# SBUF buffer layout, tile-to-row mapping, and load/store scheduling of a hand-synchronised GELU-gate kernel

A Trainium2 kernel in Tile, reviewed for correctness before it was run.

## The reference

~~~python
import numpy as np
from scipy.special import erf
def setup_inputs():
    batch, seq, dim = (32, 512, 2048)
    return {'x': np.random.randn(batch, seq, dim).astype(np.float32)}
def reference(x: np.ndarray) -> np.ndarray:
    half_dim = x.shape[-1] // 2
    x1, x2 = (x[..., :half_dim].copy(), x[..., half_dim:].copy())
    gelu_x1 = 0.5 * x1 * (1 + erf(x1 / np.sqrt(2)))
    return (gelu_x1 * x2).astype(np.float32)
import numpy as _np_drawn
_drawn = setup_inputs
def setup_inputs():
    _np_drawn.random.seed(182683824)
    return _drawn()
~~~

## The kernel before

This version passed the check below.

~~~python
from contextlib import ExitStack
import concourse.bass as bass
import concourse.tile as tile
from concourse import bass_utils, mybir
from concourse._compat import with_exitstack
GELU = mybir.ActivationFunctionType.Gelu
@with_exitstack
def kernel_body(
    ctx: ExitStack,
    tc: tile.TileContext,
    x: bass.AP,
    out: bass.AP,
):
    nc = tc.nc
    P = nc.NUM_PARTITIONS
    x_flat = x.flatten_outer_dims()
    out_flat = out.flatten_outer_dims()
    n_rows, dim = x_flat.shape
    half = dim // 2
    R = 8
    x_t = x_flat.rearrange("(n p r) d -> n p r d", p=P, r=R)
    o_t = out_flat.rearrange("(n p r) d -> n p r d", p=P, r=R)
    n_tiles = x_t.shape[0]
    x_bufs = [nc.alloc_sbuf_tensor(f"x{k}_tile", [P, R, dim], x.dtype) for k in range(2)]
    o_bufs = [nc.alloc_sbuf_tensor(f"o{k}_tile", [P, R, half], out.dtype) for k in range(2)]
    first = [nc.alloc_semaphore(f"first{j}") for j in range(2)]
    ready = [nc.alloc_semaphore(f"ready{k}") for k in range(2)]
    gelu_done = nc.alloc_semaphore("gelu_done")
    mul_done = nc.alloc_semaphore("mul_done")
    tail_stored = nc.alloc_semaphore("tail_stored")
    opened = nc.alloc_semaphore("opened")
    scrap = nc.alloc_sbuf_tensor("scrap_tile", [8, 128], x.dtype)
    n = {sem.name: 0 for sem in [*first, *ready, gelu_done, mul_done, tail_stored, opened]}
    def counted(ins, sem, by):
        ins.then_inc(sem, by)
        n[sem.name] += by
    def load(i, rows, sem):
        ins = nc.sync.dma_start(out=x_bufs[i % 2][:, rows, :], in_=x_t[i][:, rows, :])
        counted(ins, sem, 16)
        return ins
    def store(queue, i, rows, sem):
        queue.wait_ge(mul_done, n[mul_done.name])
        counted(
            queue.dma_start(out=o_t[i][:, rows, :], in_=o_bufs[i % 2][:, rows, :]), sem, 16
        )
    opening = nc.scalar.dma_start(out=scrap[:, :], in_=x_t[0][:8, 0, :128])
    counted(opening, opened, 16)
    for ins in (
        opening,
        load(0, slice(0, 4), first[0]),
        load(0, slice(4, 8), first[1]),
        load(1, slice(0, 8), ready[1]),
    ):
        tc.no_tile_sem_insts.add(ins.ins.name)
    tc.close()
    tc.compile()
    for i in range(n_tiles):
        k = i % 2
        last = i == n_tiles - 1
        pieces = i == 0 or last
        steps = ((0, 2), (2, 4), (4, 8)) if pieces else ((0, 5), (5, 8))
        for lo, hi in steps:
            rows = slice(lo, hi)
            if i == 0 and lo % 4 == 0:
                nc.scalar.wait_ge(first[lo // 4], 16)
            elif lo == 0:
                nc.scalar.wait_ge(ready[k], n[ready[k].name])
            counted(
                nc.scalar.activation(
                    out=o_bufs[k][:, rows, :], in_=x_bufs[k][:, rows, :half], func=GELU
                ),
                gelu_done,
                1,
            )
            nc.vector.wait_ge(gelu_done, n[gelu_done.name])
            counted(
                nc.vector.tensor_mul(
                    out=o_bufs[k][:, rows, :],
                    in0=o_bufs[k][:, rows, :],
                    in1=x_bufs[k][:, rows, half:],
                ),
                mul_done,
                1,
            )
            if pieces and hi % 4 == 0:
                if last:
                    store(nc.sync, i, slice(hi - 4, hi), tail_stored)
                else:
                    store(nc.scalar, i, slice(hi - 4, hi), ready[k])
        if not pieces:
            if i == n_tiles - 2:
                store(nc.sync, i, slice(0, R), tail_stored)
            else:
                store(nc.scalar, i, slice(0, R), ready[k])
        if i + 2 < n_tiles:
            nc.sync.wait_ge(mul_done, n[mul_done.name])
            load(i + 2, slice(0, R), ready[k])
    nc.scalar.wait_ge(opened, 16)
    nc.scalar.drain()
    for sem in (*first, *ready, opened):
        nc.scalar.sem_clear(sem)
    nc.vector.drain()
    nc.vector.sem_clear(gelu_done)
    nc.sync.sem_clear(mul_done)
    nc.sync.wait_ge(tail_stored, n[tail_stored.name]).then_inc(
        tail_stored, -n[tail_stored.name]
    )
_INS = ['x']
_OUTS = [((32, 512, 1024), 'float32')]
def kernel(**inputs):
    import numpy as _np
    import concourse.bacc as _bacc
    import concourse.tile as _tile
    from concourse import mybir as _mybir
    from concourse.bass_utils import run_bass_kernel_spmd as _run
    nc = _bacc.Bacc("TRN2", target_bir_lowering=False, num_devices=1)
    arrays, args = {}, []
    for name in _INS:
        a = _np.ascontiguousarray(inputs[name])
        if a.dtype.kind in "iu":
            a = a.astype(_np.int64)
        arrays[f"in_{name}_dram"] = a
        args.append(nc.dram_tensor(f"in_{name}_dram", a.shape, _mybir.dt.from_np(a.dtype), kind="ExternalInput").ap())
    for i, (shape, dtype) in enumerate(_OUTS):
        dt = _mybir.dt.from_np(_np.dtype(dtype))
        args.append(nc.dram_tensor(f"out_{i}_dram", shape, dt, kind="ExternalOutput").ap())
    with _tile.TileContext(nc) as tc:
        kernel_body(tc, *args)
    r = _run(nc, [arrays], core_ids=[0])
    got = tuple(r.results[0][f"out_{i}_dram"] for i in range(len(_OUTS)))
    return got[0]
~~~

## The change

The change replaces separate input and output buffers with three 64 KiB-per-partition buffers in which products are packed over consumed input. An even tile's product fills the front half of its own buffer, and the following odd tile's product fills the back half of that same buffer. Tiles 2 to 13 then leave as pairs in one 8 MiB store with 64 KiB contiguous per partition. A third buffer also lets tile 2 be loaded up front, and later even tiles are loaded as soon as their buffer's stores have landed.

~~~diff
--- before.py
+++ after.py
@@ -17,15 +17,27 @@
     out_flat = out.flatten_outer_dims()
     n_rows, dim = x_flat.shape
     half = dim // 2
     R = 8
-    x_t = x_flat.rearrange("(n p r) d -> n p r d", p=P, r=R)
-    o_t = out_flat.rearrange("(n p r) d -> n p r d", p=P, r=R)
-    n_tiles = x_t.shape[0]
-    x_bufs = [nc.alloc_sbuf_tensor(f"x{k}_tile", [P, R, dim], x.dtype) for k in range(2)]
-    o_bufs = [nc.alloc_sbuf_tensor(f"o{k}_tile", [P, R, half], out.dtype) for k in range(2)]
+    n_tiles = n_rows // (P * R)
+    PAIRED = range(2, n_tiles - 2)
+    def rows_of(flat, i):
+        if i in PAIRED:
+            first = (i - i % 2) * P * R
+            block = flat[first : first + 2 * P * R, :]
+            return block.rearrange("(p r) d -> p r d", p=P)[:, (i % 2) * R : (i % 2 + 1) * R, :]
+        return flat[i * P * R : (i + 1) * P * R, :].rearrange("(p r) d -> p r d", p=P)
+    bufs = [nc.alloc_sbuf_tensor(f"m{k}_tile", [P, 2 * R, half], x.dtype) for k in range(3)]
+    def buf_of(i):
+        return 1 if i % 2 else i % 4
+    def x_rows(i, lo, hi, part):
+        pairs = bufs[buf_of(i)][:, 2 * lo : 2 * hi, :].rearrange("p (r two) d -> p r two d", two=2)
+        return pairs[:, :, part, :]
+    def out_rows(i, lo, hi):
+        at = (i % 2) * R
+        return bufs[buf_of(i - i % 2)][:, at + lo : at + hi, :]
     first = [nc.alloc_semaphore(f"first{j}") for j in range(2)]
-    ready = [nc.alloc_semaphore(f"ready{k}") for k in range(2)]
+    ready = [nc.alloc_semaphore(f"ready{k}") for k in range(3)]
     gelu_done = nc.alloc_semaphore("gelu_done")
     mul_done = nc.alloc_semaphore("mul_done")
     tail_stored = nc.alloc_semaphore("tail_stored")
     opened = nc.alloc_semaphore("opened")
@@ -33,69 +45,82 @@
     n = {sem.name: 0 for sem in [*first, *ready, gelu_done, mul_done, tail_stored, opened]}
     def counted(ins, sem, by):
         ins.then_inc(sem, by)
         n[sem.name] += by
-    def load(i, rows, sem):
-        ins = nc.sync.dma_start(out=x_bufs[i % 2][:, rows, :], in_=x_t[i][:, rows, :])
+    def load(i, lo, hi, sem):
+        pairs = bufs[buf_of(i)][:, 2 * lo : 2 * hi, :].rearrange("p (r two) d -> p r (two d)", two=2)
+        ins = nc.sync.dma_start(out=pairs, in_=rows_of(x_flat, i)[:, lo:hi, :])
         counted(ins, sem, 16)
         return ins
-    def store(queue, i, rows, sem):
+    def store(queue, i, lo, hi, sem):
         queue.wait_ge(mul_done, n[mul_done.name])
         counted(
-            queue.dma_start(out=o_t[i][:, rows, :], in_=o_bufs[i % 2][:, rows, :]), sem, 16
+            queue.dma_start(out=rows_of(out_flat, i)[:, lo:hi, :], in_=out_rows(i, lo, hi)),
+            sem,
+            16,
         )
-    opening = nc.scalar.dma_start(out=scrap[:, :], in_=x_t[0][:8, 0, :128])
+    def store_pair(queue, i, sem):
+        queue.wait_ge(mul_done, n[mul_done.name])
+        base = (i - 1) * P * R
+        both = out_flat[base : base + 2 * P * R, :].rearrange("(p r) d -> p r d", p=P)
+        counted(queue.dma_start(out=both, in_=bufs[buf_of(i - 1)][:, :, :]), sem, 16)
+    opening = nc.scalar.dma_start(out=scrap[:, :], in_=x_flat[:8, :128])
     counted(opening, opened, 16)
     for ins in (
         opening,
-        load(0, slice(0, 4), first[0]),
-        load(0, slice(4, 8), first[1]),
-        load(1, slice(0, 8), ready[1]),
+        load(0, 0, 4, first[0]),
+        load(0, 4, 8, first[1]),
+        load(1, 0, 8, ready[1]),
+        load(2, 0, 8, ready[2]),
     ):
         tc.no_tile_sem_insts.add(ins.ins.name)
     tc.close()
     tc.compile()
     for i in range(n_tiles):
-        k = i % 2
+        k = buf_of(i)
         last = i == n_tiles - 1
         pieces = i == 0 or last
         steps = ((0, 2), (2, 4), (4, 8)) if pieces else ((0, 5), (5, 8))
         for lo, hi in steps:
-            rows = slice(lo, hi)
             if i == 0 and lo % 4 == 0:
                 nc.scalar.wait_ge(first[lo // 4], 16)
             elif lo == 0:
                 nc.scalar.wait_ge(ready[k], n[ready[k].name])
             counted(
-                nc.scalar.activation(
-                    out=o_bufs[k][:, rows, :], in_=x_bufs[k][:, rows, :half], func=GELU
-                ),
+                nc.scalar.activation(out=x_rows(i, lo, hi, 0), in_=x_rows(i, lo, hi, 0), func=GELU),
                 gelu_done,
                 1,
             )
+            if n[mul_done.name]:
+                nc.vector.wait_ge(mul_done, n[mul_done.name])
             nc.vector.wait_ge(gelu_done, n[gelu_done.name])
             counted(
                 nc.vector.tensor_mul(
-                    out=o_bufs[k][:, rows, :],
-                    in0=o_bufs[k][:, rows, :],
-                    in1=x_bufs[k][:, rows, half:],
+                    out=out_rows(i, lo, hi),
+                    in0=x_rows(i, lo, hi, 0),
+                    in1=x_rows(i, lo, hi, 1),
                 ),
                 mul_done,
                 1,
             )
             if pieces and hi % 4 == 0:
                 if last:
-                    store(nc.sync, i, slice(hi - 4, hi), tail_stored)
+                    store(nc.sync, i, hi - 4, hi, tail_stored)
                 else:
-                    store(nc.scalar, i, slice(hi - 4, hi), ready[k])
-        if not pieces:
-            if i == n_tiles - 2:
-                store(nc.sync, i, slice(0, R), tail_stored)
-            else:
-                store(nc.scalar, i, slice(0, R), ready[k])
-        if i + 2 < n_tiles:
+                    store(nc.scalar, i, hi - 4, hi, ready[0])
+        if i == n_tiles - 2:
+            store(nc.sync, i, 0, R, tail_stored)
+        elif i == 1:
+            store(nc.scalar, i, 0, R, ready[0])
+        elif i % 2 and i in PAIRED:
+            store_pair(nc.scalar, i, ready[buf_of(i - 1)] if i + 3 < n_tiles else tail_stored)
+        if i % 2 and i + 2 < n_tiles:
             nc.sync.wait_ge(mul_done, n[mul_done.name])
-            load(i + 2, slice(0, R), ready[k])
+            load(i + 2, 0, R, ready[1])
+            if i + 3 < n_tiles:
+                a = buf_of(i + 3)
+                nc.sync.wait_ge(ready[a], n[ready[a].name])
+                load(i + 3, 0, R, ready[a])
     nc.scalar.wait_ge(opened, 16)
     nc.scalar.drain()
     for sem in (*first, *ready, opened):
         nc.scalar.sem_clear(sem)
~~~

## The check

The check is the build for the chip, then a run in the instruction-level simulator with its race detector on. The run must end, and the outputs must be finite and agree with the reference within bounds. The ways it can end:

A. it passes
B. a data race: two accesses to the same memory (SBUF, PSUM or DRAM) that nothing orders, a PSUM bank conflict among them
C. a semaphore race: a wait that different increments can meet, or an increment or clear that is not ordered with a wait and can change what the wait sees
D. deadlock or hang: instructions wait on each other for ever, whether the build finds the cycle, the simulator stops, or the run times out
E. NaN or inf turns up in an output or on the way
F. wrong values: finite, but they differ from the reference by more than the check allows
G. a read of memory that was never written or still holds another tile's data, or an access out of bounds
H. the build refuses the kernel: no space, an operand or instruction that the hardware rules do not allow, or a check of the builder such as low-precision accumulation
I. the chip stops the program with an error

## The review, before the run

There are 16384 rows, P·R = 1024 and 16 tiles, so `PAIRED` covers tiles 2 to 13. `buf_of` gives buffer 1 to odd tiles, buffer 0 to tiles 0, 4, 8, 12 and buffer 2 to tiles 2, 6, 10, 14.

**Packing inside one multiply (least trusted).** For an even tile, `tensor_mul` reads slots 2r and 2r+1 and writes slot r of the same buffer.
- For rows 0–4 the output is slots 0–4 and the inputs are slots 0–9, a partial overlap.
- Slot s is written at row s and was read at row s//2 ≤ s, so an ascending stream never overwrites unread input.
- The skill's VectorE page says `tensor_tensor` has no two-port mode and fp32 runs at 1×, so the split-half order that breaks overlapping copies cannot occur. A simulator that reads whole operands first gives the same values.

**Across multiplies.** Rows 5–8 write slots 5–7, which the previous multiply read. `nc.vector.wait_ge(mul_done, n[mul_done.name])` orders them, and it is skipped only when the count is 0. ScalarE's GELU on rows 5–8 touches slots 10, 12 and 14, while the earlier multiply stays within 0–9. The steps (0,2), (2,4), (4,8) separate the same way.

**Odd tile into the even buffer.** Tile 1 writes buffer 0 slots 8–15, which held tile 0 rows 4–7. The `mul_done` and `gelu_done` waits put both engines' earlier accesses before that write. Tile 0's stores read slots 0–7 only.

**Buffer 1 reuse.** `load(i + 2, 0, R, ready[1])` follows a wait for every multiply of tile i. Those multiplies waited for the GELUs. No product or store uses buffer 1.

**Buffers 0 and 2 reuse.** `nc.sync.wait_ge(ready[a], n[ready[a].name])` stands before each reload.
- `ready[0]`: three stores give 48, sync waits 48, load 4 gives 64, and ScalarE waits 64 at tile 4. The pair store at tile 5 gives 80, sync waits 80, and load 8 gives 96.
- `ready[2]`: load 2 gives 16, the tile 3 pair store gives 32, sync waits 32, load 6 gives 48, and ScalarE waits 48.
- Every wait asks for the whole total that can be outstanding, so no partial mix of DMA increments can meet it.

**Deadlock.** At i=1 sync issues load 3 before it blocks on `ready[0]`. The store it needs depends only on multiplies already fed. ScalarE can proceed to tile 2, which was preloaded. Later trips repeat this order.

**Tail.** The tile 13 pair store goes to `tail_stored` because 16 < 16 is false. The total is 16 + 16 + 32 = 64, and sync waits for all of it before subtracting. Tile 14 is stored from buffer 2 slots 0–7, and tile 15 from slots 8–11 and 12–15.

**Clears.** The final increments of `ready[0]`, `ready[1]` and `ready[2]` are loads 12, 15 and 14, and ScalarE waits for each. Sync's last waits on `ready[0]` and `ready[2]` precede the issue of loads 12 and 14, so ScalarE's clears come after them. ScalarE's last `mul_done` wait precedes the GELUs of tiles 14 and 15. VectorE's last one precedes the final multiply. Sync sees the final count before clearing.

**Row mapping.** Tile 2 reads row 2048 + 16p + r, tile 3 reads 2048 + 16p + 8 + r, and the pair store writes slot s to 2048 + 16p + s. These agree. Tiles 0, 1, 14 and 15 use the plain mapping for both load and store.

**Space, shapes, DMA.** Three 64 KiB buffers plus 512 bytes of scrap equal the old total, under about 208 KiB. The load views are [128, n, 2048] on both sides. The pair store is [128, 16, 1024] on both, and its 64 KiB run per partition matches the length the old loads used.

**Numerics and uninitialised reads.** The arithmetic is unchanged fp32 GELU and product. Each stored slot is written before its store, and ScalarE waits for each load.

The remaining doubt is a tool rule against partially overlapping operands. No page or line here shows one that applies to fp32 `tensor_tensor`.

A 88%, B 4%, C 2%, D 1%, E 0.5%, F 1.5%, G 0.5%, H 2%, I 0.5%

Forecast: A.

## The result

The version passed the check. It also gave the right result on a Trainium2 chip.

## An earlier try

An earlier version of this change failed with a semaphore race:

~~~text
SemaphoreRace: Activation (I-294) clears semaphore 102:ready0 from 144 to 0 but is not ordered after these increments of it, which may then land after it:
  Activation (I-259) (incremented it to 144)
~~~

From that version to this one:

~~~diff
--- before.py
+++ after.py
@@ -112,7 +112,7 @@
         elif i == 1:
             store(nc.scalar, i, 0, R, ready[0])
         elif i % 2 and i in PAIRED:
-            store_pair(nc.scalar, i, ready[buf_of(i - 1)])
+            store_pair(nc.scalar, i, ready[buf_of(i - 1)] if i + 3 < n_tiles else tail_stored)
         if i % 2 and i + 2 < n_tiles:
             nc.sync.wait_ge(mul_done, n[mul_done.name])
             load(i + 2, 0, R, ready[1])
~~~

## Why

**Tail store and clears.** This is the place the evidence decides. The earlier try had `store_pair(nc.scalar, i, ready[buf_of(i - 1)])`. In that version `ready[0]` counts as follows:
- Tile 0's two stores and tile 1's store bring it to 48.
- Load 4 makes 64, and the pair store at i = 5 makes 80.
- Load 8 makes 96, and the pair store at i = 9 makes 112.
- Load 12 makes 128, and the pair store at i = 13 makes 144, because `buf_of(12)` is 0.

ScalarE's last wait on `ready[0]` is for 128, at tile 12. No later load reuses that buffer, so nothing waits for 144. The detector named exactly that increment: "Activation (I-259) (incremented it to 144)". ScalarE issued the store itself, and `nc.scalar.drain()` still did not order the store's completion before `nc.scalar.sem_clear(sem)`.

The passing version selects `ready[buf_of(i - 1)] if i + 3 < n_tiles else tail_stored`. At i = 13, 16 < 16 is false, so the increment goes to `tail_stored`. That total becomes 16 for the pair, 16 for tile 14 and 32 for tile 15's two stores, which is 64. `nc.sync.wait_ge(tail_stored, n[tail_stored.name])` waits for all of it. Now `ready[0]` ends at 128 with load 12, `ready[2]` at 112 with load 14 and `ready[1]` at 128 with load 15. ScalarE waits for each of these before its tile's GELU. This one line is the whole difference between the two versions.

**Reloading a buffer.** `nc.sync.wait_ge(ready[a], n[ready[a].name])` asks for the full count, stores included, before the next load into buffer 0 or 2. At i = 1 it asks for 48, which only all three stores can supply. Without that wait, load 4 could overwrite products still being stored, which would be a data race (not run).

**Packing across instructions.** Rows 5 to 7 of an even tile write slots 5 to 7, which the previous multiply read. `nc.vector.wait_ge(mul_done, n[mul_done.name])` orders the two. The old kernel had no such wait and needed none, because its outputs lay in separate buffers. Leaving it out would rest the order on the VectorE queue alone; how the detector would treat that is not run.

ScalarE has no matching wait within a tile whose steps are (0, 5) and (5, 8). Its GELU on rows 5 to 7 touches slots 10, 12 and 14, while the multiply of rows 0 to 4 stays within slots 0 to 9.

**Overlap inside one multiply.** Slot s is written while row s is processed and was read at row s // 2, which is never later. An ascending stream therefore reads each slot before it is overwritten. The Trainium skill's page "VectorE: DVE Perf Modes" says `tensor_tensor` has no mode that splits one tensor over both read ports, and runs fp32 at one element per cycle. Both the simulator and the chip gave right values with this overlap.

**Row mapping.** Tiles 2 and 3 read rows 2048 + 16p + r and 2048 + 16p + 8 + r. The pair store writes slot s to row 2048 + 16p + s, so an odd tile's offset of `(i % 2) * R` slots matches.

**Not settled.** Only the tail change is isolated by a pair of runs. The need for each other wait is argued from the code and not run, and the speed effect of the change is not shown.

## On a chip

A simulator pass alone leaves open whether VectorE streams the overlapping multiply in ascending order, which matters because output slots 0 to 4 lie on inputs in slots 0 to 9. The code and the skill page "VectorE: DVE Perf Modes" support that order, and the reported chip run gave the right result. That run does not prove that every timing is safe.

## The review in hindsight

The forecast was right. The step that decided it is the "tile 13 pair store" arithmetic under Tail, where "16 < 16 is false" sends the last pair store to `tail_stored` for a total of 64, together with the Clears line that the final increments of the three `ready` semaphores are loads 12, 15 and 14. The earlier try failed at exactly that point, with an increment of `ready[0]` to 144 that no wait covered.

One remark concerns emphasis and is not an error. The review marked the packing inside one multiply as least trusted, and that reasoning held; the only fault the runs show, in the earlier try, lay in the hand-over of the last pair store to the clears. The review did close that place, but late and briefly. It did not say that a drain on the issuing engine would leave such a store unordered with the clear, which is why the conditional, or a wait for that store before the clear, is needed.

## What to carry to other kernels

When a change moves DMA completions to another semaphore, find the last increment of each semaphore and the wait that covers it before the clear. The last trip deserves its own count, because the reload that waits for the store on earlier trips may not follow it there. A drain on the engine that issued a DMA did not order that DMA's increment before a clear in the run shown here. When outputs are packed over inputs, list the slots each instruction reads and writes, and check the engine's port mode before trusting an ascending order inside one instruction.
